# A change to a kernel

A Trainium2 kernel in raw Bass. Each change is traced through the code before it is run; then its result is given, and at the end why.

## The inputs

From the reference program:

~~~python
D_MODEL = 1024
BATCH = 1
SEQ = 256
DEPTH = 1
MIX_WIDTH = D_MODEL
HEAD_DIM = 64
ATTN_WIDTH = MIX_WIDTH // 2
N_Q_HEADS = ATTN_WIDTH // HEAD_DIM
N_KV_HEADS = 2
KV_GROUP = N_Q_HEADS // N_KV_HEADS
KV_WIDTH = N_KV_HEADS * HEAD_DIM
WINDOW = 128
ATTN_BLOCK = 128
LRU_WIDTH = MIX_WIDTH - ATTN_WIDTH
LRU_BLOCKS = 8
LRU_BLOCK_W = LRU_WIDTH // LRU_BLOCKS
CONV_WIDTH = 4
LRU_C = 8.0
IN_SPLITS = [ATTN_WIDTH, ATTN_WIDTH + KV_WIDTH, ATTN_WIDTH + 2 * KV_WIDTH, ATTN_WIDTH + 2 * KV_WIDTH + LRU_WIDTH]
IN_COLS = ATTN_WIDTH + 2 * KV_WIDTH + 2 * LRU_WIDTH
N_EXPERTS = 32
TOP_K = 4
D_EXPERT = D_MODEL
SWIGLU_LIMIT = 7.0
SWIGLU_ALPHA = 1.702
MOE_BLOCK = 256
EPS = 1e-6
DEPTH_2 = 2
GRID_W = 64
ROPE_THETA = 10000.0
Q_BLOCK = 128
MLA_HEADS = 8
MLA_Q_LORA = 256
MLA_KV_LORA = 128
MLA_NOPE = 64
MLA_ROPE = 32
MLA_V = 64
MLA_QK = MLA_NOPE + MLA_ROPE
GQA_HEADS = 8
GQA_KV_HEADS = 2
GQA_HEAD_DIM = 64
POOL_WINDOWS = (2, 4, 8, 16)
POOL_GROUPS = 4
POOL_GROUP = 128
CONV_W = 3
def setup_inputs(seed=0):
    out = dict(first_inputs(seed))
    for name, value in second_inputs(seed + 1).items():
        if name != "x":
            out[name + "_2"] = value
    return out
def setup_inputs(seed=0):
    import zlib
    import numpy as np
    out = dict(_drawn_inputs(seed))
    spreads = {}
    factors = {'b_rg_a': 8.0,
     'b_rg_x': 8.0,
     'sinks': 8.0,
     'b_router': 3.63,
     'b_gu': 6.686,
     'b_down': 8.0,
     'mla_q_norm_g_2': 6.686,
     'mla_q_head_g_2': 7.095,
     'mla_k_head_g_2': 6.75,
     'gqa_q_head_g_2': 8.0,
     'gqa_k_head_g_2': 8.0,
     'ffn_conv_b_2': 5.591}
    for name, (base, spread) in spreads.items():
        noise = np.random.default_rng([zlib.crc32(name.encode()), seed]).standard_normal(out[name].shape)
        drawn = base * np.exp(spread * noise) if base else spread * noise
        out[name] = __import__('jax').numpy.asarray(drawn.astype(out[name].dtype))
    for name, factor in factors.items():
        out[name] = (out[name] * factor).astype(out[name].dtype)
    return out
~~~

## The kernel

This version passes the check below. Parts that the changes do not touch are left out, as marked.

~~~python
from contextlib import ExitStack
import numpy as np
import concourse.bass as bass
from concourse import mybir
F32 = mybir.dt.float32
F32R = mybir.dt.float32r
I32 = mybir.dt.int32
U32 = mybir.dt.uint32
ALU = mybir.AluOpType
ACT = mybir.ActivationFunctionType
AX = mybir.AxisListType
P = 128
T = 256
TT = T // P
D = 1024
DT = D // P
EPS = 1e-6
HD = 64
NH = 8
NE = 32
# ... lines 21 to 24 left out
FT = FF // P
# ... lines 26 to 28 left out
FEW = 64
LIMIT, ALPHA = 7.0, 1.702
RING = 24576
LRING = 16384
HEAP = 21600
UNIT = 2048
DN_K = UNIT // T
# ... lines 36 to 41 stand in the diff
        self.sem, self.per = sem, per
    def at(self, count, run=None):
        return count if run is None else run * self.per + count
class Chain:
    def __init__(self, eng, raised, run=None):
        self.eng, self.raised, self.run, self.n = eng, raised, run, 0
# ... lines 48 to 50 left out
    def settle(self):
        self.eng.wait_ge(self.raised.sem, self.raised.at(self.n, self.run))
# ... lines 53 to 61 left out
        for _, who in order:
# ... lines 63 to 66 left out
    def full(self, name):
        return self.index[name] + 1
# ... lines 69 to 71 left out
class Stream:
    def __init__(self, pieces, words, again=False):
        self.names = [n for n, _ in pieces]
        self.at, self.over = {}, {}
        owners, self.size = [], dict(pieces)
        for run in range(2 if again else 1):
            pos = 0
            for n, (name, w) in enumerate(pieces):
                if pos + w > words:
                    pos = 0
                lo, hi = pos, pos + w
                before = [o for o in owners if o[0] < hi and o[1] > lo]
                rest = [o for o in owners if o not in before]
                for a, b, o in before:
                    rest += [(a, lo, o)] * (a < lo) + [(hi, b, o)] * (b > hi)
                owners = rest + [(lo, hi, run * len(pieces) + n)]
                self.at[name] = lo
                self.over[name] = [o[2] - run * len(pieces) for o in before]
                pos += w
    def here(self, name):
        return [self.names[i] for i in self.over[name] if i >= 0]
class Arrivals:
# ... lines 94 to 99 left out
        for sig, c in zip(signals, count):
# ... lines 101 to 103 left out
    def here(self, name, run=None):
        sig, count = self.where[name]
        return sig.sem, sig.at(count, run)
def constants():
    i = np.arange(P)
    parts = {}
# ... lines 110 to 115 stand in the diff
    parts["band"] = np.concatenate([cur, prev, cur], 1)
    parts["slots"] = np.tile(np.arange(T, dtype=float), (P, 1))
    parts["experts"] = np.tile(np.arange(NE, dtype=float), (P, 1))
    def rope(rot):
        rows = T // 64
# ... lines 121 to 144 left out
    parts["mean"] = np.tile(np.concatenate(inv), (P, 1))
    at, off = {}, 0
    for k, v in parts.items():
        at[k] = (off, v.shape[1])
# ... lines 149 to 155 left out
    at, off = {}, 0
    for k, n in table.items():
        at[k] = (off, n)
        off += n
    return at, off
def build(nc, dram, out, stop=None):
# ... lines 162 to 166 left out
    def sb(name, shape, dt=F32):
        return ctx.enter_context(nc.sbuf_tensor(name, shape, dt))
    def signal(name, per=0):
        return Signal(ctx.enter_context(nc.semaphore(name)), per)
    with ctx:
        xT = sb("xT", [P, DT, T])
        consts = sb("consts_sb", [P, CN])
        vec1 = sb("vec1", [P, V1N])
        vec2_all = sb("vec2_all", [P, NL, V2N])
        vec2 = sb("vec2", [P, V2N])
# ... lines 177 to 187 stand in the diff
            o, w = CAT[name]
            return consts[:, o:o + (n or w)]
# ... lines 190 to 212 left out
        mixer = [(f"ada{j}", 8 * 512) for j in range(4)] + [("w_q", 8 * 512), ("w_kv", 8 * 384), ("w_xr", 8 * 512),
                 ("w_xg", 8 * 512)] + [(f"ada{j}", 8 * 512) for j in range(4, 12)] \
            + [("w_o0", 8 * 512), ("w_o1", 8 * 512), ("w_route", 8 * NE)]
        mix_stream = Stream(mixer, RING)
# ... lines 217 to 223 stand in the diff
            + [(f"up{j}", 8 * 2 * 256) for j in range(FT // 2)] + [(f"down{j}", FT * 256) for j in range(4)]
        lay_stream = Stream(layer, LRING, again=True)
# ... lines 226 to 229 left out
        def piece(stream, name, a, b=None):
            o = stream.at[name]
            ap = ring[:, o:o + stream.size[name]]
            return ap.rearrange("p (k n) -> p k n", k=a) if b is None else \
                ap.rearrange("p (k g n) -> p k g n", k=a, g=b)
# ... lines 235 to 241 stand in the diff
        out_stored = signal("out_stored")
        bias_sent, bias_in = signal("bias_sent"), signal("bias_in")
        bias_rows = nc.dram_tensor("bias_rows", (NE, 2 * D), F32, kind="Internal").ap()
        take = Carve()
# ... lines 246 to 252 stand in the diff
        vtok = take(TT, P)
        xr = take(4, 3 + T)
        xg = take(4, T)
        xc = take(4, T)
        lru_a, lru_u = take(4, T), take(4, T)
        lru_t = take(4, T)
        decay = take(4)
        small_done = take(1)
        mod_rows = take(512)
        w_rg = take(2 * 4, 64)
        small = take(64)
        probs = take(NH, 384)
        pT = take(2, 384)
        stat = take(8, 2, NH)
        attnT = take(4, T)
        merged = sq
# ... lines 269 to 278 stand in the diff
                         + [("ad1", "act"), ("at1", "dve")] + [(f"rg{i}", "act") for i in range(4)]
                         + [x for h in range(NH) for x in
# ... lines 281 to 285 left out
        mix_full = signal("mix_full")
# ... lines 287 to 298 left out
        sqm_ready, varm_ready, stdm_ready, merged_ready = (signal("sqm_ready"), signal("varm_ready"),
                                                           signal("stdm_ready"), signal("merged_ready"))
        x1_ready = signal("x1_ready")
# ... lines 302 to 320 stand in the diff
        ntop, chosen, gate, slot = (router[:, :, 54:55], router[:, :, 64:96], router[:, :, 96:128],
                                    router[:, :, 128:161])
        gate_of = router[:, :, 96:129]
        onehot, placef = router[:, :, 192:224], router[:, :, 56:64]
        R = ROUNDS
        gu_used, dn_used = signal("gu_used", DT - 1), signal("dn_used", 3)
        x_full, x_ready = signal("x_full", R), signal("x_ready", R)
        xT_full, xT_ready = signal("xT_full", R), signal("xT_ready", R)
        gate_full = signal("gate_full", R)
        up_full, up_taken = signal("up_full", R), signal("up_taken", R)
        g_ready, sig_ready, hid_ready = signal("g_ready", 2 * R), signal("sig_ready", 2 * R), signal("hid_ready", 2 * R)
        hidT_full, hidT_ready = signal("hidT_full", 2 * R), signal("hidT_ready", 2 * R)
        sg_full, sg_ready = signal("sg_full", R), signal("sg_ready", R)
        y_full, y_ready = signal("y_full", R), signal("y_ready", R)
        combined = signal("combined", R)
        pick_ready, pickg_ready = signal("pick_ready", 1), signal("pickg_ready", 1)
        bias_split, bias_ready, sel_ready = signal("bias_split"), signal("bias_ready"), signal("sel_ready", 1)
# ... lines 338 to 342 left out
        take = Carve(spare=True)
        L = {}
        tail = Carve()
        tail.areas[0][1] = HEAP - 3 * DT * T - 64
        assert tail.areas[0][1] >= SPLIT - (RING - LRING)
        take.areas[0][2] = tail.areas[0][1]
# ... lines 349 to 386 left out
        LF = Fills(order, 8)
# ... lines 388 to 392 left out
        S = {name: signal(f"l_{name}", per) for name, per in {
# ... lines 394 to 399 left out
        def unit(n):
# ... lines 401 to 408 left out
            hi, lo = (x[:, n % 2, 0:shape[1] * shape[2]].rearrange("p (a b) -> p a b", a=shape[1]) for x in (w_hi, w_lo))
            before = n - 2
            if before < 0:
                free = (lay_full, LF.full("wo3"))
            elif before < FT:
                free = (lay_full, LF.full(f"up{before}"))
            else:
                i, c = divmod(before - FT, 3)
                free = (lay_full, LF.full(f"dn{i}")) if c == 2 else (S["wused"], 2 * i + c + 1)
# ... lines 418 to 425 left out
        def _(sp):
            sp.dma_start(xT[:, :, :], dram["xT"].rearrange("(k p) t -> p k t", p=P)).then_inc(small_in.sem, 16)
# ... lines 428 to 434 stand in the diff
            w_in = dram["w_in"].rearrange("(k p) n -> p k n", p=P)
            w_ada = dram["w_ada"].rearrange("(k p) n -> p k n", p=P)
            w_out = dram["w_out"].rearrange("(k p) n -> p k n", p=P)
            for name, _ in mixer:
                if mix_stream.here(name):
                    sp.wait_ge(mix_full.sem, max(MIXFILLS.full(MIX_LAST[m]) for m in mix_stream.here(name)))
                here = mix_in.sem(name)
                if name.startswith("ada"):
                    j = int(name[3:])
                    sp.dma_start(piece(mix_stream, name, 8), w_ada[:, :, 512 * j:512 * (j + 1)]).then_inc(here, 16)
                elif name == "w_q":
                    sp.dma_start(piece(mix_stream, name, 8), w_in[:, :, 0:512]).then_inc(here, 16)
# ... lines 447 to 453 left out
                elif name in ("w_xr", "w_xg"):
                    c = 768 if name == "w_xr" else 1280
                    sp.dma_start(piece(mix_stream, name, 8), w_in[:, :, c:c + 512]).then_inc(here, 16)
                elif name in ("w_o0", "w_o1"):
                    c = 512 * int(name[3])
                    sp.dma_start(piece(mix_stream, name, 8), w_out[:, :, c:c + 512]).then_inc(here, 16)
                elif name == "w_route":
                    sp.dma_start(piece(mix_stream, name, 8),
                                 dram["w_router"].rearrange("(k p) n -> p k n", p=P)).then_inc(here, 16)
                if name == "w_xg":
                    sp.wait_ge(mix_drained["act"].sem, MIXFILLS.drain[MIXFILLS.index["bg"]][1])
                    sp.dma_start(bias_rows.rearrange("(j e) (b n) -> (e b) j n", e=8, n=P),
                                 bias_cols.rearrange("p (j n) -> p j n", n=P)).then_inc(bias_sent.sem, 16)
            if stop == "mix":
                sp.wait_ge(x1_ready.sem, 1)
# ... lines 469 to 503 stand in the diff
                sp.wait_ge(out_stored.sem, 16)
                return
            lay_names = [n for n, _ in layer]
            def load_layer(l, names, before):
                w_in2 = dram["w_in_2"][l].rearrange("(k p) n -> p k n", p=P)
                w_out2 = dram["w_out_2"][l].rearrange("(k p) n -> p k n", p=P)
                w_up = dram["ffn_w_up_2"][l].rearrange("(k p) (g n) -> p k g n", p=P, g=2)
                w_down = dram["ffn_w_down_2"][l].rearrange("(k p) n -> p k n", p=P)
                for name in names:
                    w = lay_stream.size[name]
# ... lines 514 to 524 stand in the diff
                    here = lay_in.sem(name)
                    if name == "w_lat":
                        sp.dma_start(piece(lay_stream, name, 8), w_in2[:, :, 0:416]).then_inc(here, 16)
                    elif name == "w_gq":
                        sp.dma_start(piece(lay_stream, name, 8), w_in2[:, :, 416:928]).then_inc(here, 16)
# ... lines 530 to 537 left out
                    elif name == "w_pool":
                        sp.dma_start(piece(lay_stream, name, 8), w_in2[:, :, 1184:1696]).then_inc(here, 16)
# ... lines 540 to 542 left out
                    elif name == "w_ukv":
                        o = lay_stream.at[name]
                        sp.dma_start(ring[:, o:o + 1024], dram["mla_w_ukv_2"][l]).then_inc(here, 16)
# ... lines 546 to 558 left out
                    elif name.startswith("wo"):
                        j = int(name[2])
                        sp.dma_start(piece(lay_stream, name, 8), w_out2[:, :, 512 * j:512 * (j + 1)]).then_inc(here, 16)
# ... lines 562 to 566 left out
                    elif name.startswith("down"):
                        j = int(name[4:])
                        sp.dma_start(piece(lay_stream, name, FT), w_down[:, :, 256 * j:256 * (j + 1)]).then_inc(here, 16)
# ... lines 570 to 581 left out
        def _(pe):
            mm = nc.tensor.matmul
# ... lines 584 to 587 left out
            def opened(fills, drained, name, run=None):
                b = fills.before(name)
                if b:
                    pe.wait_ge(drained[b[0]].sem, drained[b[0]].at(b[1], run))
                return psum[fills.bank(name)]
# ... lines 593 to 599 stand in the diff
            b = mix("ss1")
            product(b[:, 0:T], lambda k: const("ones"), lambda k: sq[:, k, :], DT).then_inc(mix_full.sem, 1)
            b = mix("bg")
            for j in range(4):
                last = nc.tensor.transpose(b[:, P * j:P * (j + 1)], v1("b_gu")[:, P * j:P * (j + 1)], ident)
            last.then_inc(mix_full.sem, 1)
            def modulation(r):
# ... lines 607 to 614 left out
                last.then_inc(mix_full.sem, 1)
                pe.wait_ge(mix_drained["act"].sem, MIXFILLS.drain[MIXFILLS.index[f"ad{r}"]][1])
# ... lines 617 to 619 left out
                last.then_inc(mix_full.sem, 1)
            modulation(0)
            pe.wait_ge(h_ready.sem, 8)
            for name, w_name, i in (("q0", "w_q", 0), ("q1", "w_q", 1), ("kd", "w_kv", 0), ("v", "w_kv", 1),
# ... lines 624 to 634 left out
                last.then_inc(mix_full.sem, 1)
            pe.wait_ge(mix_drained["act"].sem, MIXFILLS.drain[MIXFILLS.index["v"]][1])
            for h in range(NH):
# ... lines 638 to 640 left out
                mm(b[:, P:3 * P], qT[r, h // 2, P:T], kT[r, h // 4, :], start=True, stop=True) \
                    .then_inc(mix_full.sem, 1)
# ... lines 643 to 645 left out
            for g in range(2):
                for i in range(2):
# ... lines 648 to 652 left out
                    last.then_inc(mix_full.sem, 1)
            pe.wait_ge(probs_ready.sem, 1)
            for h in range(NH):
# ... lines 656 to 658 left out
                last.then_inc(mix_full.sem, 1)
                if h % 2:
                    b = mix(f"o{h // 2}")
                    for g in (h - 1, h):
                        pe.wait_ge(mix_drained["act"].sem, MIXFILLS.drain[MIXFILLS.index[f"pt{g}"]][1])
# ... lines 664 to 669 left out
                    last.then_inc(mix_full.sem, 1)
            modulation(2)
            pe.wait_ge(sqm_ready.sem, 2)
            for name, o in (("ssa", 0), ("ssl", 4)):
                b = mix(name)
                product(b[:, 0:T], lambda k: const("ones"), lambda k: sqm[:, o + k, :], 4).then_inc(mix_full.sem, 1)
            pe.wait_ge(merged_ready.sem, 2)
            for i in range(4):
# ... lines 678 to 683 left out
                last.then_inc(mix_full.sem, 1)
# ... lines 685 to 688 left out
            product(b[:, 0:T], lambda k: const("ones"), lambda k: sq[:, k, :], DT).then_inc(mix_full.sem, 1)
# ... lines 690 to 696 left out
            last.then_inc(mix_full.sem, 1)
# ... lines 698 to 703 left out
            mm(b[0:1, 64:96], const("ones", 1), chosen[:, 1, :], start=False, stop=True).then_inc(mix_full.sem, 1)
            for i in range(4):
                b = mix(f"ht{i}")
                for k in range(4):
                    last = nc.tensor.transpose(b[:, P * k:P * (k + 1)],
                                               h2T[:, 4 * (i % 2) + k, P * (i // 2):P * (i // 2 + 1)], ident)
                last.then_inc(mix_full.sem, 1)
            pe.wait_ge(gate_ready.sem, 1)
            b = mix("gT")
# ... lines 713 to 718 stand in the diff
            for d in range(DT):
                mm(acc[d], b_down[:, P * d:P * (d + 1)], gateT[0:NE, :], start=d % 2 == 0, stop=False,
                   skip_group_check=True)
            pe.wait_ge(slots_ready.sem, 2)
            both = (slice(0, FEW), slice(FEW, P))
# ... lines 724 to 731 left out
            def turn_gathered():
                for c in range(4):
                    last = nc.tensor.transpose(psum[0][:, P * c:P * (c + 1)], x_tok[:, P * c:P * (c + 1)], ident)
                return last
            def combine():
                for c in range(4):
                    for f in range(2):
# ... lines 739 to 745 stand in the diff
                    pe.wait_ge(xT_ready.sem, xT_ready.at(R + r * u, e))
# ... lines 747 to 759 stand in the diff
                                          start=False, stop=k == DT - 1, skip_group_check=True)
                            if k == DT - 1 and g == 0:
                                last.then_inc(gate_full.sem, u)
                        if final and k < DT - 1:
                            last.then_inc(gu_used.sem, 1)
                    last.then_inc(up_full.sem, u)
# ... lines 766 to 776 left out
                    gather(0 if final else r + 1).then_inc(x_full.sem, u)
                    pe.wait_ge(sg_ready.sem, sg_ready.at(R + (r + 1) * u, e))
                    for h in range(2):
                        if h == 1:
                            pe.wait_ge(up_taken.sem, up_taken.at((r + 1) * u, e))
# ... lines 782 to 788 stand in the diff
                    turn_gathered().then_inc(xT_full.sem, u)
                    for k in range(DT):
# ... lines 791 to 798 stand in the diff
                                      start=k == 0, stop=k == DT - 1)
                        if final and k % 2 and k < DT - 1:
                            last.then_inc(dn_used.sem, 1)
                    last.then_inc(y_full.sem, u)
            pe.wait_ge(pick_ready.sem, 1)
            gather(0).then_inc(x_full.sem, R)
# ... lines 805 to 819 stand in the diff
            pe.wait_ge(sq_ready.sem, 3)
            product(psum[0][:, 0:T], lambda k: const("ones"), lambda k: hT[:, k, :], DT).then_inc(fin_full.sem, 1)
            if stop == "moe":
                return
            with pe.Fori(0, NL) as l:
# ... lines 825 to 839 left out
                def done(sig, n=1):
                    pe.wait_ge(S[sig].sem, S[sig].at(n, l))
# ... lines 842 to 854 left out
                product(b[:, 0:T], lambda k: const("ones"), lambda k: L["sq"][:, k, :], DT).then_inc(lay_full.sem, 1)
# ... lines 856 to 992 left out
                for f in range(FT):
                    done("wlo", f + 1)
                    _, _, hi, lo, _ = unit(f)
# ... lines 996 to 1005 left out
                for i in range(4):
                    b = halves(lay(f"dn{i}"))
                    for c in range(3):
# ... lines 1009 to 1011 left out
                        _, _, hi, lo, _ = unit(FT + 3 * i + c)
                        for q in range(hi.shape[1]):
                            k = DN_K * c + q
                            for a in range(2):
                                wh, wl = hi[:, q, P * a:P * (a + 1)], lo[:, q, P * a:P * (a + 1)]
                                mm(b[:, a, :], wh, f_hi[:, k, :], start=k == 0 and a == 0, stop=False, skip_group_check=True)
                                mm(b[:, a, :], wh, f_lo[:, k, :], start=False, stop=False, skip_group_check=True)
                                last = mm(b[:, a, :], wl, f_hi[:, k, :], start=False, stop=k == FT - 1,
                                          skip_group_check=True)
                        last.then_inc(S["wused"].sem if c < 2 else lay_full.sem, 1)
# ... lines 1022 to 1028 stand in the diff
            def out_of(name, dst, src=None, func=ACT.Copy, **kw):
                b = full(name)
                f(dst, b[:, :].rearrange("p (a b) -> p a b", a=2) if src is None else src(b), func, **kw) \
                    .then_inc(mix_drained["act"].sem, 1)
            f(sq[:, :, :], xT[:, :, :], ACT.Square).then_inc(sq_ready.sem, 1)
# ... lines 1034 to 1045 left out
            act.wait_ge(mix_drained["act"].sem, MIXFILLS.drain[MIXFILLS.index["xr1"]][1])
# ... lines 1047 to 1065 left out
            act.wait_ge(mix_drained["act"].sem, MIXFILLS.drain[MIXFILLS.index["rg3"]][1])
# ... lines 1067 to 1070 left out
            for h in range(NH):
                b = full(f"pt{h}")
                f(pT[:, h % 2, :], b[:, 0:384], ACT.Copy).then_inc(mix_drained["act"].sem, 1)
# ... lines 1074 to 1081 left out
            act.wait_ge(mix_drained["act"].sem, MIXFILLS.drain[MIXFILLS.index["o3"]][1])
            f(sqm[:, 0:4, :], attnT, ACT.Square).then_inc(sqm_ready.sem, 1)
            f(sqm[:, 4:8, :], lru_a, ACT.Square).then_inc(sqm_ready.sem, 1)
# ... lines 1085 to 1089 left out
            f(sq[:, :, :], xT[:, :, :], ACT.Square).then_inc(sq_ready.sem, 1)
# ... lines 1091 to 1093 left out
            for t in range(TT):
                f(gexp[:, t, :], top8[:, t, 0:TOPK], ACT.Exp, bias=ntop[:, t, :], accum_out=gsum[:, t, 0:1]) \
                    .then_inc(gate_exp.sem, 1)
            for i in range(4):
# ... lines 1098 to 1105 stand in the diff
                for r in range(rounds):
                    for h in range(2):
                        act.wait_ge(g_ready.sem, g_ready.at((2 * r + h + 1) * u, e))
                        f(act_s[:, T * h:T * (h + 1)], act_g[:, T * h:T * (h + 1)], ACT.Sigmoid, scale=ALPHA) \
                            .then_inc(sig_ready.sem, u)
                    act.wait_ge(combined.sem, combined.at((r + 1) * u, e))
                    act.wait_ge(sg_full.sem, sg_full.at((r + 1) * u, e))
                    f(sgT, psum[3][:, 0:T], ACT.Copy).then_inc(sg_ready.sem, u)
                    act.wait_ge(x_full.sem, x_full.at(R + (r + 1) * u, e))
                    f(x_tok, psum[2], ACT.Copy).then_inc(x_ready.sem, u)
                    act.wait_ge(xT_full.sem, xT_full.at(R + (r + 1) * u, e))
                    f(xgT.rearrange("p a b c -> p (a b c)"), psum[0], ACT.Copy).then_inc(xT_ready.sem, u)
                    act.wait_ge(y_full.sem, y_full.at((r + 1) * u, e))
                    f(y_sb, psum[2], ACT.Copy).then_inc(y_ready.sem, u)
            act.wait_ge(x_full.sem, R)
            f(x_tok, psum[2], ACT.Copy).then_inc(x_ready.sem, R)
            act.wait_ge(xT_full.sem, R)
            f(xgT.rearrange("p a b c -> p (a b c)"), psum[0], ACT.Copy).then_inc(xT_ready.sem, R)
# ... lines 1124 to 1139 left out
            with act.Fori(0, NL) as l:
                def full(name):
                    act.wait_ge(lay_full.sem, lay_full.at(LF.full(name), l))
                    return psum[LF.bank(name)]
# ... lines 1144 to 1149 left out
                def ready(sig, n=1):
                    act.wait_ge(S[sig].sem, S[sig].at(n, l))
# ... lines 1152 to 1157 left out
                f(L["sq"], xT[:, :, :], ACT.Square).then_inc(S["sq1"].sem, 1)
# ... lines 1159 to 1163 left out
                f(L["krope"][64:96, :], b[64:96, T:2 * T], ACT.Copy).then_inc(lay_drained["act"].sem, 1)
# ... lines 1165 to 1184 left out
                f(L["sq"][0:MQ], L["mq"][0:MQ], ACT.Square).then_inc(S["qsq"].sem, 1)
# ... lines 1186 to 1193 left out
                f(L["sq"][0:MQ], L["mk"][0:MQ], ACT.Square).then_inc(S["ksq"].sem, 1)
# ... lines 1195 to 1219 left out
                for i in range(4):
                    act.wait_ge(lay_drained["dve"].sem, lay_drained["dve"].at(LF.drain[LF.index[f"wo{i}"]][1], l))
                    f(L["sq"][:, 2 * i:2 * i + 2, :], xT[:, 2 * i:2 * i + 2, :], ACT.Square).then_inc(S["sq2"].sem, 1)
                def leading(n):
                    name, src, hi, _, free = unit(n)
                    act.wait_ge(*lay_in.here(name, l))
                    act.wait_ge(free[0].sem, free[0].at(free[1], l))
                    f(hi, src, ACT.Copy).then_inc(S["whi"].sem, 1)
# ... lines 1228 to 1230 left out
                for i in range(2):
                    ready("hfull", i + 1)
                    f(h_hi[:, 4 * i:4 * i + 4, :], h_full[:, 4 * i:4 * i + 4, :], ACT.Copy).then_inc(S["hhi"].sem, 1)
                leading(1)
                for ft in range(FT + 2):
# ... lines 1236 to 1248 left out
                    if ft >= 2:
                        ready("ffact", ft - 1)
                        f(f_hi[:, ft - 2, :], ff_t[:, (ft - 2) % 4, :], ACT.Copy).then_inc(S["fhi"].sem, 1)
                for n in range(FT + 2, FT + 12):
                    leading(n)
# ... lines 1254 to 1260 stand in the diff
                return psum[MIXFILLS.bank(name)]
            def taken(ins):
                ins.then_inc(mix_drained["dve"].sem, 1)
            def own(name):
                dve.wait_ge(mix_drained["dve"].sem, MIXFILLS.drain[MIXFILLS.index[name]][1])
# ... lines 1266 to 1314 left out
            v.tensor_tensor(stat[:, 3, :, :], sinks, stat[:, 0, :, :], ALU.subtract).then_inc(negmax_ready.sem, 1)
# ... lines 1316 to 1437 left out
            v.tensor_scalar(slot[:, :, 0:NE], slot[:, :, 0:NE], -1.0, None, ALU.add).then_inc(slots_ready.sem, 1)
# ... lines 1439 to 1441 left out
            v.tensor_copy(small_done, gsum[:, 0, 0:1]).then_inc(slots_ready.sem, 1)
# ... lines 1443 to 1446 left out
            def select_gates(e):
                for t in range(TT):
                    twice = const("slots").rearrange("p (r s) -> p r s", s=FEW).unsqueeze(2).to_broadcast([P, R, 2, FEW])
                    ins = v.tensor_scalar(pickg[:, t, :].rearrange("p (r f s) -> p r f s", r=R, f=2), twice,
                                          slot[:, t, bass.ds(e, 1)],
                                          gate_of[:, t, bass.ds(e, 1)], ALU.is_equal, ALU.mult)
# ... lines 1453 to 1460 stand in the diff
            v.memset(y_sb, 0.0).then_inc(y_ready.sem, R)
# ... lines 1462 to 1468 stand in the diff
                for r in range(rounds):
                    final = r == rounds - 1
                    if final:
                        dve.wait_ge(x_full.sem, x_full.at(R + r * u, e))
                        select(e + 1).then_inc(pick_ready.sem, 1)
                    dve.wait_ge(gate_full.sem, gate_full.at((r + 1) * u, e))
                    v.tensor_scalar(act_g[:, 0:T], psum[0][:, 0:T], LIMIT, None, ALU.min).then_inc(g_ready.sem, u)
                    v.tensor_scalar(act_g[:, T:2 * T], psum[0][:, T:2 * T], LIMIT, None, ALU.min).then_inc(g_ready.sem, u)
                    dve.wait_ge(g_ready.sem, g_ready.at((2 * r + 2) * u, e))
                    dve.wait_ge(up_full.sem, up_full.at((r + 1) * u, e))
                    for h in range(2):
                        part = slice(T * h, T * (h + 1))
                        ins = v.tensor_scalar(act_u[:, part], psum[1][:, part], LIMIT, -LIMIT, ALU.min, ALU.max)
                        ins.then_inc((e_chain if h == 0 else up_taken).sem, u)
                        if h == 0:
                            dve.wait_ge(e_chain.sem, e_chain.at((3 * r + 1) * u, e))
                        else:
                            dve.wait_ge(up_taken.sem, up_taken.at((r + 1) * u, e))
                        v.scalar_tensor_tensor(out=act_u[:, part], in0=act_u[:, part], scalar=1.0, in1=act_g[:, part],
# ... lines 1488 to 1494 stand in the diff
                dve.wait_ge(sg_full.sem, sg_full.at(R, e))
                select_gates(e + 1).then_inc(pickg_ready.sem, 1)
                dve.wait_ge(up_full.sem, up_full.at(R, e))
                select_bias(e + 1).then_inc(sel_ready.sem, 1)
            with dve.Fori(0, NE) as e:
# ... lines 1500 to 1507 left out
            dve.wait_ge(combined.sem, combined.at(R, NE))
# ... lines 1509 to 1523 left out
            with dve.Fori(0, NL) as l:
                c = Chain(dve, l_dchain, l)
                def full(name):
                    dve.wait_ge(lay_full.sem, lay_full.at(LF.full(name), l))
                    return psum[LF.bank(name)]
# ... lines 1529 to 1534 left out
                def ready(sig, n=1):
                    dve.wait_ge(S[sig].sem, S[sig].at(n, l))
# ... lines 1537 to 1554 left out
                c.mark(v.tensor_tensor(L["sq"][:, 0:2, :], L["cq"], L["cq"], ALU.mult))
                v.tensor_tensor(L["sq"][:, 2, :], L["ckv"], L["ckv"], ALU.mult).then_inc(S["lsq"].sem, 1)
                out_act("gk")
                c.mark(v.tensor_tensor(L["sq"][:, 3:7, :], L["gq"], L["gq"], ALU.mult))
# ... lines 1559 to 1649 left out
                def rest(n):
                    _, src, hi, lo, _ = unit(n)
# ... lines 1652 to 1712 left out
        def _(pool):
# ... lines 1714 to 1750 left out
def kernel(**inputs):
# ... lines 1752 to 1764 left out
    def rows(v, reps):
# ... lines 1766 to 1778 left out
        layers.append(np.concatenate([two[k] for k in VEC2], 1))
# ... lines 1780 to 1791 left out
    arrays, dram = {}, {"const_at": const_at}
    for name, a in sent.items():
        arrays[f"in_{name}"] = np.ascontiguousarray(a)
        dram[name] = nc.dram_tensor(f"in_{name}", a.shape, F32, kind="ExternalInput").ap()
# ... lines 1796 to 1799 left out
~~~

## The check

Each version is built for the chip and then run in the instruction-level simulator with its race detector on. The run must end, and the outputs must be finite and agree with the reference within bounds. A version can fail by a data race, a semaphore race, a deadlock, NaN or inf, wrong values, a read of memory that it has not written, or a refusal by the build. The simulator fills memory that was never written with NaN and refuses most reads of bytes that still belong to an earlier tile.

## Change 1, to the kernel above

~~~diff
--- before.py
+++ after.py
@@ -36,6 +36,7 @@
 SPLIT = 2 * DT * T + 4 * UNIT + 2 * FT * T
 STOP = None
 LCH = {"dve": 116, "pool": 19}
+SLOTS, TURN = 18, 6
 ROUNDS = 4
 class Signal:
     def __init__(self, sem, per=0):
@@ -110,6 +111,7 @@
     parts["ident"] = np.eye(P)
     parts["ones"] = np.ones((P, P))
     parts["pair"] = (i[:, None] // HD == i[None, :] // HD).astype(float)
+    parts["eye2"] = np.tile(np.eye(HD, HD + 1), (2, 1))
     parts["earlier"] = (i[:, None] < i[None, :]).astype(float)
     cur = np.where(i[None, :] <= i[:, None], 0.0, NEG)
     prev = np.where(i[None, :] > i[:, None], 0.0, NEG)
@@ -177,11 +179,14 @@
         counts_i = sb("counts_i", [1, NE + 1], I32)
         with nc.sbuf_tensor("ring", [P, RING], F32) as ring, nc.sbuf_tensor("heap", [P, HEAP], F32) as heap:
             pass
+        with nc.sbuf_tensor("below_annex", [P, RING], F32),                 nc.sbuf_tensor("annex", [P, SLOTS * UNIT - RING], F32) as annex:
+            pass
         sb("layer_ring", [P, LRING])
         h_hi, h_lo = sb("h_hi", [P, DT, T], F32R), sb("h_lo", [P, DT, T], F32R)
         w_hi, w_lo = sb("w_hi", [P, 2, UNIT], F32R), sb("w_lo", [P, 2, UNIT], F32R)
         f_hi, f_lo = sb("f_hi", [P, FT, T], F32R), sb("f_lo", [P, FT, T], F32R)
-        bias_hi, bias_lo = sb("bias_hi", [P, 2, 512], F32R), sb("bias_lo", [P, 2, 512], F32R)
+        sb("below_bias", [P, RING + HEAP - 2 * 320 - 48 - 48 - 128 - 1024 - 39936])
+        bias_pair = sb("bias_pair", [P, 2, 512], F32R)
         bias_sel = sb("bias_sel", [P, 2, FEW], F32R)
         psum = [ctx.enter_context(nc.psum_tensor(f"bank{b}", [P, 512], F32))[:, :] for b in range(8)]
         def const(name, n=None):
@@ -217,7 +222,21 @@
         MIX_LAST = {**{f"ada{j}": f"ad{j // 4}" for j in range(12)}, "w_q": "q1", "w_kv": "v", "w_xr": "xr1", "w_xg": "xg1",
                     "w_o0": "mo1", "w_o1": "mo3", "w_route": "rt"}
         EXPERT = [(f"gu{k}", 2 * D) for k in range(DT)] + [(f"dn{j}", 2 * D) for j in range(4)]
-        exp_stream = Stream(EXPERT, RING)
+        chunk_of = {name: c for c, (name, _) in enumerate(EXPERT)}
+        def slot_of(name, odd):
+            c = chunk_of[name]
+            return (annex if odd and c < TURN else ring)[:, UNIT * c:UNIT * (c + 1)]
+        def arrival_of(name, odd, run):
+            sig = exp_in[name, odd if chunk_of[name] < TURN else 0]
+            return sig.sem, sig.at(16, run)
+        def last_use(c, e):
+            if c < DT - 1:
+                return gu_used.sem, gu_used.at(c + 1, e)
+            if c == DT - 1:
+                return up_full.sem, up_full.at(R, e)
+            if c < len(EXPERT) - 1:
+                return dn_used.sem, dn_used.at(c - DT + 1, e)
+            return y_full.sem, y_full.at(R, e)
         layer = [("w_lat", 8 * 416), ("w_gq", 8 * 512), ("w_gkv", 8 * 384), ("w_pool", 8 * 512), ("w_uq", 2 * 768),
                  ("w_ukv", 1024), ("pool_w", 4 * P)] + [(f"gate{j}", 8 * 3 * 256) for j in range(4)] \
             + [(f"br{b}", 4 * D) for b in range(3)] + [(f"wo{j}", 8 * 512) for j in range(2)] \
@@ -235,7 +254,8 @@
         small_in = signal("small_in")
         mix_in = Arrivals([signal(f"mix_in{i}") for i in range(8)],
                           [(n, {"w_kv": 5}.get(n, 1)) for n, _ in mixer])
-        exp_in = {n: signal(f"in_{n}", 16) for n, _ in EXPERT}
+        exp_in = {(n, odd): signal(f"in_{n}_{odd}", 16) for c, (n, _) in enumerate(EXPERT)
+                  for odd in range(2 if c < TURN else 1)}
         lay_in = Arrivals([signal(f"lay_in{i}") for i in range(11)],
                           [(n, {"w_gkv": 5}.get(n, 3 if n[:4] == "gate" else 2 if n[:2] == "up" else 1))
                            for n, _ in layer])
@@ -246,7 +266,7 @@
         hT = take(DT, T)
         sq = take(DT, T)
         rstd = take(2, T)
-        modT = take(48)
+        modT = heap[:, HEAP - 2 * 320 - 96:HEAP - 2 * 320 - 48]
         scale1, scale2 = take(8), take(8)
         qT = take(4, T)
         kT = take(2, T)
@@ -269,10 +289,10 @@
         gel, lru_h = hT[:, 0:4, :], hT[:, 4:8, :]
         sqm = hT
         lru_d = xr[:, :, 3:3 + T]
-        b_down = heap[0:NE, 19800:19800 + D]
-        assert take.areas[0][1] <= 19800, take.areas
+        b_down = qT.rearrange("p a b -> p (a b)")[0:NE, :]
+        assert take.areas[0][1] <= 18720, take.areas
         bias_cols = heap[:, 18720:18720 + 512]
-        bias_raw = heap[0:2 * NE, 13720:13720 + 1024].rearrange("p (a b) -> p a b", a=2)
+        bias_raw = xc.rearrange("p a b -> p (a b)").rearrange("p (a b) -> p a b", a=2)
         MIXFILLS = Fills([("ss1", "dve"), ("bg", "act"), ("ad0", "act"), ("at0", "dve"), ("q0", "act"), ("q1", "act"), ("kd", "act"), ("v", "act"),
                           ("xr0", "act"), ("xr1", "act"), ("xg0", "act"), ("xg1", "act")]
                          + [(f"s{h}", "dve") for h in range(NH)]
@@ -302,19 +322,19 @@
         top_ready, gate_exp = signal("top_ready"), signal("gate_exp")
         chosen_ready, gate_ready, slots_ready = signal("chosen_ready"), signal("gate_ready"), signal("slots_ready")
         h2T = hT
-        htok = sq.rearrange("p a b -> p (a b)").rearrange("p (a b) -> p a b", a=TT)
         take_e = Carve()
-        take_e.areas[0][1] = 2 * DT * T + 2 * T + 64
+        take_e.areas[0][1] = SLOTS * UNIT - RING
+        htok = take_e(TT, D)
         x_tok = take_e(512)
         xgT = take_e(4, 2, FEW)
         act_g, act_u, act_s = take_e(512), take_e(512), take_e(512)
-        hid, hidT, y_sb = take_e(512), take_e(512), take_e(512)
+        hidT, y_sb = take_e(512), take_e(512)
         sgT = take_e(T)
         pick, pickg = take_e(TT, T), take_e(TT, 2 * T)
-        gateT = take_e(T)
+        gateT = x_tok[:, 0:T]
         expert_end = take_e.areas[0][1]
         router_at = HEAP - TT * 320
-        assert expert_end <= router_at, (expert_end, router_at)
+        assert RING + expert_end <= RING + HEAP - 2 * 320 - 96 - 128 - 1024, (expert_end, router_at)
         router = heap[:, router_at:HEAP].rearrange("p (a b) -> p a b", a=TT)
         lg, top8, place, gexp, gsum = (router[:, :, 0:32], router[:, :, 32:40], router[:, :, 40:48],
                                        router[:, :, 48:52], router[:, :, 52:54])
@@ -428,7 +448,6 @@
             sp.dma_start(vec1[:, :], dram["vec1"]).then_inc(small_in.sem, 16)
             sp.dma_start(consts[:, :], dram["consts"]).then_inc(small_in.sem, 16)
             sp.dma_start(vec2_all[:, :, :], dram["vec2"]).then_inc(small_in.sem, 16)
-            sp.dma_start(b_down, dram["b_down"]).then_inc(small_in.sem, 16)
             for g, w in enumerate(("w_rg_a", "w_rg_x")):
                 sp.dma_start(w_rg[:, 4 * g:4 * g + 4, :],
                              dram[w].rearrange("(t b) i j -> (b i) t j", b=2)).then_inc(small_in.sem, 16)
@@ -469,35 +488,37 @@
                 sp.dma_start(out.rearrange("(k p) t -> p k t", p=P), xT[:, :, :]).then_inc(out_stored.sem, 16)
                 sp.wait_ge(out_stored.sem, 16)
                 return
-            def load_expert(e, free):
+            def load_chunk(name, e, odd):
                 gu = dram["w_gu"][e].rearrange("(k p) n -> p k n", p=P)
                 dn = dram["w_down"][e].rearrange("(k p) n -> p k n", p=P)
-                for name, _ in EXPERT:
-                    sp.wait_ge(*free(name))
-                    j = int(name[2])
-                    if name.startswith("gu"):
-                        sp.dma_start(piece(exp_stream, name, 1)[:, 0, :], gu[:, j, :]).then_inc(exp_in[name].sem, 16)
-                    else:
-                        sp.dma_start(piece(exp_stream, name, 2), dn[:, 2 * j:2 * j + 2, :]).then_inc(exp_in[name].sem, 16)
-            def after_mixer(name):
-                lo = exp_stream.at[name]
-                return mix_full.sem, max(MIXFILLS.full(MIX_LAST[m]) for m, w in mixer
-                                         if mix_stream.at[m] < lo + exp_stream.size[name] and mix_stream.at[m] + w > lo)
-            def after_expert(e):
-                def free(name):
-                    j = int(name[2])
-                    if name.startswith("gu"):
-                        return (gu_used.sem, gu_used.at(j + 1, e)) if j < DT - 1 else (up_full.sem, up_full.at(R, e))
-                    return (dn_used.sem, dn_used.at(j + 1, e)) if j < 3 else (y_full.sem, y_full.at(R, e))
-                return free
+                j = int(name[2])
+                if name.startswith("gu"):
+                    sp.dma_start(slot_of(name, odd), gu[:, j, :]).then_inc(arrival_of(name, odd, None)[0], 16)
+                else:
+                    sp.dma_start(slot_of(name, odd).rearrange("p (k n) -> p k n", k=2), dn[:, 2 * j:2 * j + 2, :]) \
+                      .then_inc(arrival_of(name, odd, None)[0], 16)
             sp.wait_ge(bias_sent.sem, 16)
-            sp.wait_ge(mix_full.sem, MIXFILLS.full("o3"))
-            for f in range(2):
-                sp.dma_start(bias_raw[NE * f:NE * (f + 1)].rearrange("e g (c n) -> e (g c) n", n=P),
+            sp.wait_ge(sqm_ready.sem, 2)
+            for g in range(4):
+                f = g % 2
+                sp.dma_start(bias_raw[NE * g:NE * (g + 1)].rearrange("e g (c n) -> e (g c) n", n=P),
                              bias_rows.rearrange("e (b f n) -> f e b n", f=2, n=P)[f]).then_inc(bias_in.sem, 16)
-            load_expert(0, after_mixer)
-            with sp.Fori(0, NE - 1) as e:
-                load_expert(e + 1, after_expert(e))
+            sp.dma_start(b_down, dram["b_down"]).then_inc(bias_in.sem, 16)
+            for c, (name, w) in enumerate(EXPERT):
+                sp.wait_ge(mix_full.sem, max(MIXFILLS.full(MIX_LAST[m]) for m, size in mixer
+                                             if mix_stream.at[m] < (c + 1) * w and mix_stream.at[m] + size > c * w))
+                load_chunk(name, 0, 0)
+            sp.wait_ge(x_full.sem, R)
+            sp.wait_ge(bias_ready.sem, 1)
+            for c, (name, _) in enumerate(EXPERT):
+                if c >= TURN:
+                    sp.wait_ge(*last_use(c, 0))
+                load_chunk(name, 1, 1)
+            with sp.Fori(0, NE // 2 - 1) as i:
+                for odd in range(2):
+                    for c, (name, _) in enumerate(EXPERT):
+                        sp.wait_ge(*last_use(c, 2 * i + odd + (c >= TURN)))
+                        load_chunk(name, 2 * i + 2 + odd, odd)
             if stop == "moe":
                 sp.wait_ge(xin_ready.sem, 8)
                 sp.dma_start(out.rearrange("(k p) t -> p k t", p=P), xT[:, :, :]).then_inc(out_stored.sem, 16)
@@ -514,11 +535,8 @@
                     if lay_stream.here(name):
                         sp.wait_ge(lay_full.sem, lay_full.at(max(LF.full(LAY_LAST[m]) for m in lay_stream.here(name)), l))
                     elif before is None:
-                        j = (lay_stream.at[name] + w - 1) // exp_stream.size["gu0"]
-                        if j < DT - 1:
-                            sp.wait_ge(gu_used.sem, gu_used.at(j + 1, NE - 1))
-                        else:
-                            sp.wait_ge(up_full.sem, up_full.at(R, NE - 1))
+                        last = (lay_stream.at[name] + w - 1) // UNIT
+                        sp.wait_ge(*last_use(last, NE - 1 if last >= TURN else NE - 2))
                     else:
                         sp.wait_ge(lay_full.sem, lay_full.at(max(LF.full(LAY_LAST[lay_names[i]])
                                                                  for i in lay_stream.over[name]), before))
@@ -593,7 +611,7 @@
             def halves(bank, parts=P):
                 return bank[0:parts, :].rearrange("p (a b) -> p a b", a=2)
             ident = const("ident")
-            pe.wait_ge(small_in.sem, 7 * 16)
+            pe.wait_ge(small_in.sem, 6 * 16)
             def mix(name):
                 return opened(MIXFILLS, mix_drained, name)
             pe.wait_ge(sq_ready.sem, 1)
@@ -713,6 +731,7 @@
             for t in range(TT):
                 last = nc.tensor.transpose(b[0:NE, P * t:P * (t + 1)], gate[:, t, :], ident)
             last.then_inc(mix_full.sem, 1)
+            pe.wait_ge(bias_in.sem, 5 * 16)
             acc = [psum[4 + d // 2][:, T * (d % 2):T * (d % 2) + T] for d in range(DT)]
             pe.wait_ge(mix_drained["act"].sem, MIXFILLS.count["act"])
             pe.wait_ge(mix_drained["dve"].sem, MIXFILLS.count["dve"])
@@ -739,7 +758,7 @@
                         last = mm(acc_of(f, c), y_sb[both[f], P * c:P * (c + 1)], sgT[both[f], :], start=False, stop=True,
                                   skip_group_check=True)
                 return last
-            def expert(e, rounds):
+            def expert(e, odd, run, rounds):
                 u = R // rounds
                 for r in range(rounds):
                     final = r == rounds - 1
@@ -747,13 +766,12 @@
                     if r == 0:
                         pe.wait_ge(sel_ready.sem, sel_ready.at(1, e))
                     for g in range(2):
-                        for n, rows in enumerate((bias_hi, bias_lo)):
-                            mm(psum[g], bias_sel[0:2 * NE].rearrange("p a b -> p (a b)"), rows[0:2 * NE, g, :], start=n == 0,
-                               stop=False, skip_group_check=True)
+                        mm(psum[g], bias_sel.rearrange("p a b -> p (a b)"), bias_pair[:, g, :], start=True, stop=False,
+                           skip_group_check=True)
                     for k in range(DT):
                         if r == 0:
-                            pe.wait_ge(exp_in[f"gu{k}"].sem, exp_in[f"gu{k}"].at(16, e))
-                        wt = piece(exp_stream, f"gu{k}", 2).rearrange("p g (c f n) -> p g c f n", f=2, n=P)
+                            pe.wait_ge(*arrival_of(f"gu{k}", odd, run if k < TURN else e))
+                        wt = slot_of(f"gu{k}", odd).rearrange("p (g c f n) -> p g c f n", g=2, f=2, n=P)
                         for g in range(2):
                             for f in range(2):
                                 last = mm(psum[g][both[f], :], xgT[:, k % 4, k // 4, :], wt[:, g, :, f, :],
@@ -782,7 +800,7 @@
                         pe.wait_ge(hid_ready.sem, hid_ready.at((2 * r + h + 1) * u, e))
                         for i in range(2):
                             last = nc.tensor.transpose(psum[3 if h == 0 else 1][:, P * i:P * (i + 1)],
-                                                       hid[:, T * h + P * i:T * h + P * (i + 1)], ident)
+                                                       act_u[:, T * h + P * i:T * h + P * (i + 1)], ident)
                         last.then_inc(hidT_full.sem, u)
                     pe.wait_ge(g_ready.sem, g_ready.at((2 * r + 2) * u, e))
                     pe.wait_ge(x_ready.sem, x_ready.at(R + (r + 1) * u, e))
@@ -791,8 +809,8 @@
                         if k % 4 == 0:
                             pe.wait_ge(hidT_ready.sem, hidT_ready.at((2 * r + k // 4 + 1) * u, e))
                         if r == 0 and k % 2 == 0:
-                            pe.wait_ge(exp_in[f"dn{k // 2}"].sem, exp_in[f"dn{k // 2}"].at(16, e))
-                        wt = piece(exp_stream, f"dn{k // 2}", 2)[:, k % 2, :]
+                            pe.wait_ge(*arrival_of(f"dn{k // 2}", odd, e))
+                        wt = slot_of(f"dn{k // 2}", odd).rearrange("p (k n) -> p k n", k=2)[:, k % 2, :]
                         o = P * (k // 2) + FEW * (k % 2)
                         for f in range(2):
                             last = mm(psum[2][both[f], :], hidT[:, o:o + FEW], wt[:, 512 * f:512 * (f + 1)],
@@ -805,15 +823,17 @@
             pe.wait_ge(x_ready.sem, R)
             turn_gathered().then_inc(xT_full.sem, R)
             pe.wait_ge(bias_ready.sem, 1)
-            with pe.Fori(0, NE) as e:
-                n = pe.value_load(counts_i[0:1, bass.ds(e, 1)], min_val=0, max_val=T)
-                with pe.If(n > P):
-                    expert(e, 4)
-                with pe.Else():
-                    with pe.If(n > FEW):
-                        expert(e, 2)
+            with pe.Fori(0, NE // 2) as i:
+                for odd in range(2):
+                    e = 2 * i + odd
+                    n = pe.value_load(counts_i[0:1, bass.ds(e, 1)], min_val=0, max_val=T)
+                    with pe.If(n > P):
+                        expert(e, odd, i, 4)
                     with pe.Else():
-                        expert(e, 1)
+                        with pe.If(n > FEW):
+                            expert(e, odd, i, 2)
+                        with pe.Else():
+                            expert(e, odd, i, 1)
             pe.wait_ge(y_ready.sem, y_ready.at(R, NE))
             combine().then_inc(combined.sem, R)
             pe.wait_ge(xT_ready.sem, xT_ready.at(R, NE))
@@ -1022,7 +1042,7 @@
         @block.scalar
         def _(act):
             f = nc.scalar.activation
-            act.wait_ge(small_in.sem, 7 * 16)
+            act.wait_ge(small_in.sem, 6 * 16)
             def full(name):
                 act.wait_ge(mix_full.sem, MIXFILLS.full(name))
                 return psum[MIXFILLS.bank(name)]
@@ -1098,8 +1118,8 @@
                 out_of(f"ht{i}", htok[:, i // 2, 512 * (i % 2):512 * (i % 2 + 1)], lambda b: b[:, :])
             b = full("gT")
             f(gateT[0:NE, :], b[0:NE, 0:T], ACT.Copy).then_inc(mix_drained["act"].sem, 1)
-            act.wait_ge(bias_in.sem, 32)
-            f(bias_hi[0:2 * NE], bias_raw, ACT.Copy).then_inc(bias_split.sem, 1)
+            act.wait_ge(bias_in.sem, 5 * 16)
+            f(bias_pair[:, :, :], bias_raw, ACT.Copy).then_inc(bias_split.sem, 1)
             act.wait_ge(slots_ready.sem, 2)
             def expert(e, rounds):
                 u = R // rounds
@@ -1254,7 +1274,7 @@
         @block.vector
         def _(dve):
             v = nc.vector
-            dve.wait_ge(small_in.sem, 7 * 16)
+            dve.wait_ge(small_in.sem, 6 * 16)
             d = Chain(dve, d_chain)
             def full(name):
                 dve.wait_ge(mix_full.sem, MIXFILLS.full(name))
@@ -1453,8 +1473,7 @@
                 return ins
             def select_bias(e):
                 for f in range(2):
-                    ins = v.tensor_copy(bias_sel[0:2 * NE, f, :],
-                                        const("ident")[0:2 * NE, bass.ds(e + NE * f, 1)].to_broadcast([2 * NE, FEW]))
+                    ins = v.tensor_copy(bias_sel[:, f, :], const("eye2")[:, bass.ds(e + NE * f, 1)].to_broadcast([P, FEW]))
                 return ins
             select(0).then_inc(pick_ready.sem, 1)
             select_gates(0).then_inc(pickg_ready.sem, 1)
@@ -1462,7 +1481,8 @@
             v.memset(sgT, 0.0).then_inc(sg_ready.sem, R)
             select_bias(0).then_inc(sel_ready.sem, 1)
             dve.wait_ge(bias_split.sem, 1)
-            v.tensor_tensor(bias_lo[0:2 * NE], bias_raw, bias_hi[0:2 * NE].bitcast(F32), ALU.subtract).then_inc(bias_ready.sem, 1)
+            v.tensor_tensor(bias_pair[2 * NE:P], bias_raw[2 * NE:P], bias_pair[2 * NE:P].bitcast(F32), ALU.subtract) \
+                .then_inc(bias_ready.sem, 1)
             def expert(e, rounds):
                 u = R // rounds
                 c = Chain(dve, e_chain, e)
@@ -1488,7 +1508,7 @@
                                                op0=ALU.add, op1=ALU.mult).then_inc(e_chain.sem, u)
                         dve.wait_ge(e_chain.sem, e_chain.at((3 * r + (2 if h == 0 else 3)) * u, e))
                         dve.wait_ge(sig_ready.sem, sig_ready.at((2 * r + h + 1) * u, e))
-                        v.tensor_tensor(hid[:, part], act_u[:, part], act_s[:, part], ALU.mult).then_inc(hid_ready.sem, u)
+                        v.tensor_tensor(act_u[:, part], act_u[:, part], act_s[:, part], ALU.mult).then_inc(hid_ready.sem, u)
                     for h in range(2):
                         dve.wait_ge(hidT_full.sem, hidT_full.at((2 * r + h + 1) * u, e))
                         v.tensor_copy(hidT[:, T * h:T * (h + 1)], psum[3 if h == 0 else 1][:, 0:T]).then_inc(hidT_ready.sem, u)
~~~

### Trace

1. Hunks, in order.
   - `SLOTS, TURN = 18, 6`; the constant `eye2` [128, 65].
   - `below_annex`/`annex`, `below_bias`; `bias_pair` replaces `bias_hi`/`bias_lo`.
   - `slot_of`, `arrival_of`, `last_use` replace `exp_stream`; `exp_in` is keyed by parity.
   - `modT` moves to the heap's end; `b_down` is laid on `qT`, `bias_raw` on `xc`.
   - `take_e` starts at 12288; `htok` joins it, `hid` goes, `gateT` lies on `x_tok`.
   - SP: four bias DMAs, `b_down` under `bias_in`, and a two-parity expert loop.
   - Layer loads use `last_use`; `small_in` waits drop from 7 to 6.
   - PE: a `bias_in` wait, one bias matmul per gate, and unrolled parity.
   - ACT and DVE: `bias_pair` split, `select_bias` on `eye2`, `act_u` in place of `hid`.

2. Addresses in floats. `annex` follows a `below_annex` of RING floats, so it is heap[0:12288] (36864 − 24576). `below_bias` is 24576 + 21600 − 640 − 96 − 128 − 1024 − 39936 = 4352. The constant 39936 equals 16384 + 4096 + 8192 + 512·FT for FT = 22. So `bias_pair` starts at absolute 44288 (heap 19712), `bias_sel` at 45312, and it ends at 45440, which is heap 20864. `modT` begins exactly there, 20864 to 20912. No overlap.

3. New `take_e`, heap offsets: `htok` 12288–14336, `x_tok` –14848, `xgT` –15360, `act_g/u/s` –16896, `hidT`, `y_sb` –17920, `sgT` –18176, `pick` –18688, `pickg` –19712. The assert gives 44288 <= 44288, so the build accepts it.

4. Mixer `Carve`. The old expert start `2 * DT * T + 2 * T + 64` = 4672 equals `hT`, `sq`, `rstd`, `modT` 48 and two scales of 8, so the carve starts at 0 and is packed. New offsets: `hT` 0, `sq` 2048, `rstd` 4096, scales 4608, `qT` 4624, `kT` 5648, `vtok` 6160, `xr` 6416 (1036), `xg` 7452, `xc` 8476, `lru_a` 9500, `lru_u` 10524, `lru_t` 11548, `decay` 12572, `small_done` 12576, `mod_rows` 12577, `w_rg` 13089, `small` 13601, `probs` 13665, `pT` 16737, `stat` 17505, `attnT` 17633 to 18657. That satisfies `<= 18720`. The old `bias_raw` at 13720 fell just inside the old `probs` at 13713, which agrees.

5. Which mixer names are still written when `htok` is live? `small_done` is at heap 12576, and `htok[:, 0, :]` covers 12288 to 13312, so `small_done` is `htok[:, 0, 288]`. Formerly `htok` was `sq` and the old expert carve ended at 10816, so nothing met it.
   The writers: ACT, for `ht0`, does `out_of(f"ht{i}", htok[:, i // 2, 512 * (i % 2):512 * (i % 2 + 1)], ...)`, columns 0 to 511. DVE does `v.tensor_copy(small_done, gsum[:, 0, 0:1]).then_inc(slots_ready.sem, 1)`.

6. Is that pair ordered? ACT issues the Exps that produce `gsum` and raise `gate_exp`, then the `ht` copies. DVE needs `gsum`, so its copy is after the Exps, but the `ht0` copy waits only on PE's `mix_full`. PE issues the `ht` transposes before `pe.wait_ge(gate_ready.sem, 1)`. ACT waits on `slots_ready` only after all the `ht` copies, so nothing printed puts DVE's write before ACT's. In the other direction DVE would need a wait that covers ACT's `ht0` copy, such as one on ACT's drain count; lines 1439 to 1441 are left out. Even with such a wait, the DVE write would land last and replace token features with `gsum`. Without it, two engines write the same bytes unordered. The Trainium skill's architecture page says the engines run in parallel and meet only through semaphores.

7. Does `pickg` (18688–19712) meet `bias_cols` (18720–19232)? Yes. The store out of `bias_cols` raises `bias_sent`; its wait is on SP after every mixer load. PE waits `bias_in` later, and DVE's `dve.wait_ge(bias_split.sem, 1)` stands after `select_gates(0)`. No printed semaphore puts the DMA's read before DVE's write of `pickg`. The store is issued early, around `w_xg`, and later loads on the queue are waited on, so a physical clash is unlikely. An edge remains unprinted for lines 1443 to 1446.

8. `qT` and `xc` as DMA targets: SP waits `sqm_ready` 2, raised by ACT after `o3` has drained, long after the scores read `qT`; the second square reads the finished `lru_a`. PE's `bias_in` 80 and ACT's 80 count five DMAs of 16. Only the full total is awaited, so sharing that semaphore gives no early pass.

9. Loading the annex for expert 1: SP waits `x_full` R and `bias_ready`. `gather(0)` follows the transposes of `h2T` and the `b_down` matmuls in PE order, and `bias_ready` follows both readers of `xc`. Closed by those two waits.

10. Stream counts. i = 0, odd = 0: chunks 0–5 wait `last_use(c, 0)` and load expert 2 to ring; chunks 6–11 wait `last_use(c, 1)`. A middle trip, i = 7, loads 16 and 17; the last, i = 14, loads 30 and 31. Arrivals: the parity semaphores use run i, the single ones use e, both 16 per run. PE for expert 0 needs nothing beyond the first load. No cycle.

11. Bias: rows 0–63 of `bias_pair` hold the rounded values, and rows 64–127 become `bias_raw` minus the rounded value, in place, elementwise. `eye2` column e + 32·f selects both rows; column 64 at e = 32 is zero. One K = 128 matmul with `start=True` is the old sum.

12. `act_u` for `hid`: DVE rewrites `act_u` next round only after both `hidT_full` waits, which follow the transposes. `gateT` on `x_tok`: ACT overwrites it after `x_full` R, behind PE's reads. Closed.

13. Ranking: the `htok`/`small_done` collision arises on every run, as two unordered writes by ACT and DVE; the `pickg`/`bias_cols` pair is a second unordered access. The race detector is expected to report before the values are compared; wrong values are the fallback if an unseen wait orders the first pair.

Verdict before the run: it fails with a data race (chance of passing: 13 in 100).

### Result

The version failed with a data race.

~~~text
RaceCondition: Single-core race (core 0)
WRITE(heap) without proper synchronization with prior op WRITE(heap) which is Activation instruction #70, but this WRITE is only synchronized with Activation instructions through #69.
Prior Instruction I-5691 : ACT Activation wait:S[mix_full]>=50 out=[dt.float32@heap_set+12288:[[21600, 128], [1, 512]]] in=[dt.float32@bank1_set:[[512, 128], [1, 512]], 0, 1, 0] func=ActivationFunctionType.Copy  update:S[mix_drained_act]++1
Current Instruction I-6992 : DVE TensorCopy wait:S[gate_ready]>=1 out=[dt.float32@heap_set+12576:[[21600, 128], [1, 1]]] in=[dt.float32@heap_set+21012:[[21600, 128], [1, 1]]]  update:S[slots_ready]++1
~~~

## Trying a fix

Step 5 found this, with the missing order in step 6: ACT #70 (I-5691) is `ht0` at 12288, and DVE I-6992 writes `small_done` at 12576. `small_done` needs bytes outside `htok`. Step 7's `pickg`/`bias_cols` pair needs the `bias_split` wait earlier.

~~~diff
--- before.py
+++ after.py
@@ -269,4 +269,5 @@
         modT = heap[:, HEAP - 2 * 320 - 96:HEAP - 2 * 320 - 48]
         scale1, scale2 = take(8), take(8)
+        small_done = take(1)
         qT = take(4, T)
         kT = take(2, T)
@@ -278,5 +279,4 @@
         lru_t = take(4, T)
         decay = take(4)
-        small_done = take(1)
         mod_rows = take(512)
         w_rg = take(2 * 4, 64)
@@ -1476,4 +1476,5 @@
                     ins = v.tensor_copy(bias_sel[:, f, :], const("eye2")[:, bass.ds(e + NE * f, 1)].to_broadcast([P, FEW]))
                 return ins
+            dve.wait_ge(bias_split.sem, 1)
             select(0).then_inc(pick_ready.sem, 1)
             select_gates(0).then_inc(pickg_ready.sem, 1)
@@ -1481,5 +1482,4 @@
             v.memset(sgT, 0.0).then_inc(sg_ready.sem, R)
             select_bias(0).then_inc(sel_ready.sem, 1)
-            dve.wait_ge(bias_split.sem, 1)
             v.tensor_tensor(bias_pair[2 * NE:P], bias_raw[2 * NE:P], bias_pair[2 * NE:P].bitcast(F32), ALU.subtract) \
                 .then_inc(bias_ready.sem, 1)
~~~

`small_done` moves to 4624, outside `take_e`, and the annex load over it waits behind `slots_ready` through `x_full`. Carve totals stay equal, with `qT` through `decay` one float higher. ACT raises `bias_split` without needing `select(0)`, so no cycle arises, and `bias_sent` then precedes `pickg`. The main risk is another reuse in left-out lines, such as `small` under `htok` or a later use of `small_done`. Chance of passing: 72 in 100.

The patched version passed the check.

The pass confirms the patch (not run on a chip). Moving `small_done` cures the collision and keeps the change whole. Whether `pickg` needed the earlier `bias_split` wait rests on left-out lines: "needs the `bias_split` wait earlier" was not shown. For that pair the wait could stand between `select(0)` and `select_gates(0)`, since `pick` ends at 18688, below `bias_cols` at 18720. By the printed lines, heap 20912 to 20960 could also hold `small_done`.

## Why change 1 failed

Before the change, disjoint bytes protected the pair: `small_done` sat at 12624, above the old expert carve's end at 10816, and `htok` was `sq`.

The rule comes from the message and from the Trainium skill's architecture page: engines run in parallel and are ordered only by semaphores. A chip could be harmed: if DVE lands last, feature 288 of the first 128 tokens becomes `gsum` (not run).

The trace in hindsight. The forecast before the run was right, and by the real cause. Steps 4 to 6 decided it. The message settles the doubt about the omitted lines before DVE's copy: they did not order it after `ht0`.

Step 13 claims more than was shown in "is a second unordered access": step 7 had shown only that no printed line orders `pickg` against `bias_cols`. The patched version orders that pair by the earlier `bias_split` wait, so its pass does not tell whether an unprinted line already did. Step 7's "a physical clash is unlikely" was a guess.

The recounted addresses, totals and semaphore counts in steps 2 to 5 and 8 to 11 hold, those of `bias_pair` and `bias_sel` on FT = 22, a value that the printed lines do not give.

To carry over. When a change moves a buffer onto another carve's bytes, recompute every entry of the old carve, including one-word scratch targets. For each that falls inside, check that its reads and writes are ordered before the new owner's first write or, where it is written anew, after the new owner's last use.
